# A change to a kernel

A Trainium2 kernel in raw Bass. Each change is traced through the code before it is run; then its result is given, and at the end why.

## The inputs

From the reference program:

~~~python
D_MODEL = 1024
BATCH = 1
SEQ = 512
DEPTH = 2
DEC_BATCH = 8
DEC_SEQ = 1
PAST_LEN = 4096
PAGE_SIZE = 128
MLA_HEADS = 8
Q_RANK = 384
KV_RANK = 256
NOPE_DIM = 64
ROPE_DIM = 32
V_DIM = 64
MLA_WIDTH = MLA_HEADS * V_DIM
ROPE_THETA = 10000.0
Q_BLOCK = 128
GMLP_GROUPS = 8
GMLP_CHUNK = 128
GMLP_WIDTH = 512
GMLP_GDIM = GMLP_WIDTH // GMLP_GROUPS
GLA_HEADS = 4
GLA_DK = 64
GLA_DV = 128
GLA_KW = GLA_HEADS * GLA_DK
GLA_VW = GLA_HEADS * GLA_DV
GLA_GATE_RANK = 16
GLA_TAU = 16.0
GLA_CHUNK = 64
N_BRANCH = 3
D_FF = ((8 * D_MODEL // 3 + 255) // 256) * 256
IN_SPLITS = (Q_RANK, KV_RANK, ROPE_DIM, GMLP_WIDTH, GMLP_WIDTH, GLA_KW, GLA_KW, GLA_VW,
             GLA_GATE_RANK, GLA_VW, N_BRANCH * D_MODEL)
D_IN = sum(IN_SPLITS)
kernel_name = 'hybrid_mla_gmlp_gla_decoder_step'
~~~

The reference program's inputs, by name, type and shape:

~~~text
x_prompt: float32 [1, 512, 1024]
x_sample: float32 [8, 1, 1024]
cache_ckv: float32 [2, 320, 128, 256]
cache_krope: float32 [2, 320, 128, 32]
state_gla: float32 [2, 8, 4, 64, 128]
page_table: int32 [8, 32]
g_mix: float32 [2, 1024]
w_in: float32 [2, 1024, 6320]
g_q: float32 [2, 384]
w_uq: float32 [2, 384, 8, 96]
g_kv: float32 [2, 256]
w_uk: float32 [2, 256, 8, 64]
w_uv: float32 [2, 256, 8, 64]
g_v: float32 [2, 512]
b_v: float32 [2, 512]
w_s: float32 [2, 8, 128, 128]
b_s: float32 [2, 8, 128]
w_a2: float32 [2, 16, 256]
b_a: float32 [2, 256]
g_gla: float32 [2, 128]
w_pa: float32 [2, 512, 1024]
w_pb: float32 [2, 512, 1024]
w_pc: float32 [2, 512, 1024]
w_o: float32 [2, 1024, 1024]
g_ffn: float32 [2, 1024]
w_gu: float32 [2, 1024, 5632]
w_down: float32 [2, 2816, 1024]
g_final: float32 [1024]
~~~

## The kernel

This version passes the check below. Parts that the changes do not touch are left out, as marked.

~~~python
import numpy as np
from contextlib import ExitStack
import concourse.bass as bass
from concourse import mybir
F32, F32R, BF16, I32 = mybir.dt.float32, mybir.dt.float32r, mybir.dt.bfloat16, mybir.dt.int32
ALU, ACT, AX = mybir.AluOpType, mybir.ActivationFunctionType, mybir.AxisListType
D, TP, TS, DEPTH, DEC = 1024, 512, 8, 2, 8
T, HT = TP + TS, (TP + TS) // 2
KD = D // 128
PAGE, NPG = 128, 32
H, QR, KVR, NOPE, ROPE = 8, 384, 256, 64, 32
GW, GH, GV = 512, 4, 128
DFF = 2816
KF = DFF // 128
C_Q, C_KV, C_KR, C_U, C_V = 0, 384, 640, 672, 1184
C_GQ, C_GK, C_GV, C_GA, C_GG, C_GATE = 1696, 1952, 2208, 2720, 2736, 3248
SC = float((NOPE + ROPE) ** -0.5)
NEG = -1e30
LEVELS = [16, 8, 4, 2, 1, 32, 64]
POFF = {3: 0, 0: 512, 2: 640, 1: 1024}
# ... lines 21 to 30 stand in the diff
    pos = np.concatenate([np.arange(TP), np.full(TS, NPG * PAGE)]).astype(np.float32)
    inv = np.power(np.float32(10000.0), -np.arange(16, dtype=np.float32) * np.float32(2.0) / np.float32(32.0)).astype(np.float32)
    ang = (pos[None, :] * inv[:, None]).astype(np.float32)
    cos, sin = np.cos(ang), np.sin(ang)
    cos2, sin2 = np.concatenate([cos, cos]), np.concatenate([-sin, sin])
    one = np.ones((64, T), np.float32)
    rot = np.concatenate([one, cos2, sin2, cos2, sin2, one, cos2, cos2, cos2, cos2, sin2, sin2, sin2, sin2])
    rot = rot.reshape(4, 128, T).transpose(1, 0, 2).reshape(128, 4 * T)
    i = np.arange(128)
    ident = np.eye(128)
    neg = np.where(i[None, :] <= i[:, None], 0.0, NEG)
    tri = (i[:, None] <= i[None, :]).astype(np.float32)
    row, col = i[:, None] % 32, np.arange(32)[None, :]
    lev = [(row // L + 1 == col // L) & (col // L % 2 == 1) for L in LEVELS[:5]] + [row == col]
    lev = np.stack(lev, 1).reshape(128, -1)
    fold = np.zeros((128, 2, 4, ROPE))
    for d in range(32):
        for half in (0, 32):
            fold[64 + half + d, 0, :, d] = 1.0
            fold[half + d, 1, :, d] = 1.0
    new = np.full((128, 8), NEG)
    pick = np.zeros((128, 2))
    for p in range(128):
# ... lines 54 to 69 left out
def host_slab(name, v, l):
# ... lines 71 to 77 left out
    if name == "uv":
        return rows(v["w_uv"], 0, 2, block(0, 512))
# ... lines 80 to 110 left out
def nk_of(name):
# ... lines 112 to 115 left out
    return {"q": 3, "P": 4}.get(name[0], 8)
def slab_columns(name):
    return nk_of(name) * (512 if name == "uv" else 128)
def laid_out(v):
    v = {n: (x.reshape(DEPTH, x.shape[1], -1) if n in ("w_uq", "w_uk", "w_uv") else x) for n, x in v.items()}
# ... lines 121 to 126 left out
    out["wpack"] = np.stack([np.concatenate([host_slab(n, v, l) for n, _ in slabs], axis=1) for l in range(DEPTH)])
    pages = v["cache_ckv"].shape[1]
    latent = v["cache_ckv"].reshape(DEPTH, pages, PAGE, 2, 128).transpose(0, 1, 4, 3, 2).reshape(DEPTH, pages, 128, 2 * PAGE)
    roped = v["cache_krope"].reshape(DEPTH, pages, 4, PAGE // 4, ROPE).transpose(0, 1, 2, 4, 3).reshape(DEPTH, pages, 128, PAGE // 4)
# ... lines 131 to 137 left out
    out["w_a2"] = np.concatenate([v["w_a2"].reshape(DEPTH, -1, 256), v["b_a"].reshape(DEPTH, 1, 256)], axis=1)
    for n in ("state_gla", "w_uv"):
        out[n] = v[n]
    return out
class Signals:
# ... lines 143 to 153 left out
    def mark(self, key, event=None, by=1):
        sem = self.sem(key)
        self.count[key] += by
        self.last = (key, self.count[key])
        if event is not None:
            layer = -1 if event.split()[0] in ("raw", "whi", "wlo") else self.layer
            assert (layer, event) not in self.at, event
            self.at[layer, event] = self.last
        return sem, by
    def same(self, event, other):
        self.at[self.layer, event] = self.at[self.layer, other]
    def upto(self, event, layer=None):
        if not self.known:
            return self.sem("pages_loaded"), 16
        layer = self.layer if layer is None else layer
        key, value = self.known[layer, event] if (layer, event) in self.known else self.known[-1, event]
        return self.sem(key), value
# ... lines 171 to 173 left out
def plan():
    groups, slabs, narrow = [], [], set()
    def lin(*names):
        for n in names:
            groups.append(n)
            slabs.append((n, n))
    lin("ckv0")
    groups.append("n1")
    lin("ckv1", "krA")
    groups.append("nkv")
    lin("krB", "cq0", "cq1", "cq2")
    groups.extend(["nq", "v01", "v23", "smpT"])
    slabs.append(("uv", "v23"))
    def key(j):
        groups.append(f"k{j}")
        slabs.append((f"uk{j}", f"k{j}"))
    def scores(h):
        groups.extend([f"s{h}a", f"s{h}b"])
    lin("v0", "q0", "q1")
    key(0)
    lin("v1")
    scores(0)
    lin("q2", "v2")
    for h in range(8):
        if h < 7:
            scores(h + 1)
        if h:
            groups.append(f"o{h - 1}")
        groups.append(f"pt{h}a")
        if h in PROMPT_FILLERS:
            lin(PROMPT_FILLERS[h])
        else:
            groups.extend({4: ["bm"], 5: ["ql"], 7: ["bv", "Sn"]}[h])
        groups.append(f"pt{h}b")
        if h % 2 == 0 and h < 6:
            key((h + 2) // 2)
        if h + 3 < 8:
            lin(f"q{h + 3}")
    groups.append("o7")
# ... lines 213 to 219 stand in the diff
            groups.extend([f"mx{i}" for i in range(4)])
    groups.extend(["at", "as"])
    lin("g10")
    groups.extend(["pn", "pt0n", "O"])
    for c in range(8):
        if c < 7:
            groups.append(f"pt{c + 1}n")
        if c == 2:
            groups.append("bb")
        lin(f"P1{c}")
        lin(f"g1{c + 1}" if c < 7 else "g00")
    narrow.update(groups[wide:])
    groups.extend(["Vt0", "Vt1", "D0", "D1", "Ot"])
    between = (["oh", "Ks0", "g01"], ["P00", "Us0"], ["Ks1", "g02", "os0"], ["P01", "Us1"], ["g03", "os1"], ["P02"], ["g04"])
    for n, names in enumerate(between):
        groups.extend([f"L{2 * n}", f"L{2 * n + 1}"])
        for name in names:
            (lin if name[0] in "gP" else groups.append)(name)
    groups.extend(["Kt0", "Kt1"])
    lin("P03")
    groups.extend(["U0", "U1"])
    lin("g05")
    groups.append("oc0")
    lin("P04")
    groups.extend(["no00", "no01", "oc1"])
    lin("g06")
    groups.extend(["no10", "no11"])
# ... lines 247 to 252 left out
    for f in range(KF):
        lin(f"gt{f}")
        if f == 0:
            groups.append("n2")
        lin(f"up{f}")
    for m in range(8):
        groups.append(f"dn{m}")
        slabs.extend((f"dn{m}{i}", f"dn{m}") for i in range(3))
    return groups, slabs, narrow
def prompt_banks(g):
# ... lines 263 to 265 left out
    if len(g) == 2 and g[1].isdigit():
        return {"v": [3, 4], "u": [3, 4], "q": [6, 7], "k": [2], "o": [5]}.get(g[0])
# ... lines 268 to 272 left out
def places(groups, narrow):
    at, before, held, turn = {}, {}, {}, 0
    first, used = {}, [-3, -3, -2, -2, -4, -4, -1, -1]
    for n, g in enumerate(groups):
        if prompt_banks(g):
            banks = prompt_banks(g)
        elif g[0] == "K" and g[1].isdigit():
# ... lines 280 to 301 left out
        before[g] = sorted({held[b] for b in banks if b in held}, key=groups.index)
        first[g] = [b for b in banks if b not in held]
        held.update({b: g for b in banks})
    return at, before, {g: sorted({held[b] for b in banks}, key=groups.index) for g, banks in first.items()}
# ... lines 306 to 320 left out
def trunk(nc, a, known):
    groups, slabs, narrow = plan()
    first_bank, before, ahead = places(groups, narrow)
    si = {n: i for i, (n, _) in enumerate(slabs)}
    NS = len(slabs)
    stack = ExitStack()
    with stack:
        S = Signals(nc, stack, known)
        mark, upto, own = S.mark, S.upto, S.own
        cursor = [(nc.sbuf_base + 31) // 32 * 32]
        top = [0]
        def sb(name, shape, dt=F32):
            size = int(np.prod(shape[1:])) * mybir.dt.size(dt)
            t = nc.alloc_sbuf_tensor_at(name, shape, dt, offset=cursor[0])
            cursor[0] += (size + 31) // 32 * 32
            top[0] = max(top[0], cursor[0])
            return t
# ... lines 338 to 342 left out
        cursor[0] = raw_at
# ... lines 344 to 361 left out
        cursor[0] = x_at
        brh[1], brl[1] = sb("hbh", [128, 4, T], F32R), sb("hbl", [128, 4, T], F32R)
        cursor[0] = x_at
        brh[0], brl[0] = sb("hah", [128, 4, T], F32R), sb("hal", [128, 4, T], F32R)
        cursor[0] = fixed
        oah, oal = sb("oah", [128, 4, TP], F32R), sb("oal", [128, 4, TP], F32R)
        mix_at = fixed + 16640
        cursor[0] = mix_at
        macc = sb("macc", [128, KD, T])
        after_acc = cursor[0]
        cursor[0] = mix_at
# ... lines 373 to 378 left out
        assert cursor[0] <= after_acc
        cursor[0] = after_acc
# ... lines 381 to 391 left out
        after_queries = cursor[0]
# ... lines 393 to 396 left out
        after_heads = cursor[0]
        vh, vl = sb("vh", [128, 4, 512], F32R), sb("vl", [128, 4, 512], F32R)
        PTh = sb("PTh", [128, 1280], F32R)
        PTl = sb("PTl", [128, 1280], F32R)
        mx = [sb(f"mx{i}", [128, 4]) for i in range(2)]
        nmx = [sb(f"nmx{i}", [128, 4]) for i in range(2)]
        rsum = [sb(f"rsum{i}", [128, 4]) for i in range(2)]
        rrec = [sb(f"rrec{i}", [128, 4]) for i in range(2)]
        P = [P0, P1]
        tail_at = cursor[0]
        cursor[0] = mix_at
        wukT = sb("wukT", [128, 4, 2, 128])
        cursor[0] = mix_at + 6240
        vtok = sb("vtok", [128, 4, 512])
        assert cursor[0] <= after_acc
        cursor[0] = tail_at
        wsT = sb("wsT", [128, 8, 128])
        bsb, w00 = sb("bsb", [128, 4, 128]), sb("w00", [128, 4])
        cursor[0] = tail_at
        gsig = [sb(f"gsig{i}", [128, T]) for i in range(2)]
        gtmp = sb("gtmp", [128, T])
        sn8, kn = sb("sn8", [128, DEC]), sb("kn", [128, 3, DEC])
        cursor[0] = sample_at
        wuvf = sb("wuvf", [128, 2, 512])
        Oacc, OT = sb("Oacc", [128, KVR]), sb("OT", [128, 2, 128])
        assert cursor[0] <= queries_at
# ... lines 423 to 437 stand in the diff
        efs, ebl = sb("efs", [128, 2, TS]), sb("ebl", [128, 2, 4])
        mxs, lc = sb("mxs", [128, 9]), sb("lc", [128, 9])
        nms, rec = sb("nms", [128, 2]), sb("rec", [128, 4])
        wa2 = sb("wa2", [17, 256])
        zsm = sb("zsm", [128, 2, 2 * TS])
        assert cursor[0] <= tail_at, (cursor[0], tail_at)
        cursor[0] = fixed
        gqs = [sb(f"gq{i}", [128, T]) for i in range(2)]
        gks = [sb(f"gk{i}", [128, T]) for i in range(2)]
        gvs = [sb(f"gv{i}", [128, 2, T]) for i in range(2)]
        assert cursor[0] <= mix_at
        cursor[0] = after_acc
        brh[2], brl[2] = sb("hch", [128, 4, T], F32R), sb("hcl", [128, 4, T], F32R)
        after_c = cursor[0]
        cursor[0] = sq_at
        ztok, stok = sb("ztok", [128, 4, 256]), sb("stok", [128, 4, 256])
        assert cursor[0] <= var_at
        cursor[0] = sq_at
        kvs = sb("kvs", [8, 3, 128])
        cursor[0] = var_at
        bts = [sb(f"bt{p}", [128, TP]) for p in range(2)]
        assert cursor[0] <= var_at + 4160
        cursor[0] = queries_at
        S0, S1 = sb("S0", [128, DEC, 128]), sb("S1", [128, DEC, 128])
        assert cursor[0] <= after_c
        cursor[0] = after_c
        Vts = [sb(f"Vt{p}", [128, 4, 2, 128]) for p in range(2)]
        cursor[0] += 2 * 4096
        kbts = [sb(f"kbt{p}", [128, 4, 128]) for p in range(2)]
        assert cursor[0] <= after_ring
        cursor[0] -= 2 * 4096 + 2 * 2048
        Vsel = sb("Vsel", [8, 2, DEC, 128])
        cursor[0] -= 2 * 4096
        ATs = [sb(f"AT{p}", [128, 2, 4, 128]) for p in range(2)]
        cursor[0] = after_ring
        dds = [sb(f"dd{i}", [128, TP]) for i in range(3)]
        zzs = [sb(f"zz{i}", [128, TP]) for i in range(4)]
        ATd = [sb(f"ATd{p}", [128, 2, 4, 32]) for p in range(2)]
        assert cursor[0] <= after_ring + 16384
        cursor[0] -= 4096 + 2048
        hv, hr = [var, sb("hv1", [128, T])], [rs0, sb("hr1", [128, T])]
        cursor[0] = after_ring + 16384
        Salls = [sb("Sall0", [128, 5, 128])]
        cursor[0] = after_ring
        Salls.append(sb("Sall1", [128, 5, 128]))
        cursor[0] = mix_at
        mh = sb("mh", [128, KD, T], F32R)
        cursor[0] = after_c
        ml = sb("ml", [128, KD, T], F32R)
        cursor[0] = fixed
        fh, fl = sb("fh", [128, KF, T], F32R), sb("fl", [128, KF, T], F32R)
        fsig = [sb(f"fsig{i}", [128, T]) for i in range(2)]
        assert top[0] <= nc.sbuf_usable_end, (top[0], nc.sbuf_usable_end)
        PS = stack.enter_context(nc.psum_tensor("PS", [128, 8, 512], F32))
        def bank(g, b=0):
            return PS[:, first_bank[g] + b, :]
        def pair(g, n=HT):
            s = first_bank[g]
            return PS[:, s:s + 2, 0:n]
        def halves(ap):
            return ap.rearrange("p (a b) -> p a b", a=2)
        def rows(w, l, k0, nk, c0, m):
            return w[bass.ds(l, 1), k0 * 128:(k0 + nk) * 128, c0:c0 + m].rearrange("a (k p) m -> p (a k) m", p=128)
        slab_at = np.concatenate([[0], np.cumsum([slab_columns(n) for n, _ in slabs])]).tolist()
        def slab(name, hi):
            nk = nk_of(name)
            i, n = S.layer * NS + si[name], slab_columns(name)
            return (wh[i % W_RING][:, 0:n] if hi else wl[i % RAW_RING][:, 0:n]).rearrange("p (k m) -> p k m", k=nk)
        def wait_slab_used(eng, who, i):
# ... lines 507 to 509 left out
            eng.wait_ge(*upto(f"pe {last}" if is_last else f"read {name}", l))
        def load_slab(act, g):
# ... lines 512 to 514 left out
            act.dma_start(raw[g % RAW_RING][:, 0:n], a["wpack"][bass.ds(l, 1), :, slab_at[i]:slab_at[i] + n].rearrange("a p m -> p (a m)")).then_inc(*mark(f"raw_loaded{g % RAW_RING}", f"raw {g}", 16))
# ... lines 516 to 523 left out
        def _(dve):
# ... lines 525 to 557 left out
            def normed(n, src, gain, dh, dl, prefix, place=None):
                pend = []
                for k in range(n):
# ... lines 561 to 566 left out
                    pend.append((k, y))
                    if len(pend) == 2:
                        kk, yy = pend.pop(0)
                        lo(f"{prefix}{kk}", [(dl[:, kk, :], yy, dh[:, kk, :])])
                for kk, yy in pend:
                    lo(f"{prefix}{kk}", [(dl[:, kk, :], yy, dh[:, kk, :])])
# ... lines 573 to 583 left out
            dve.wait_ge(*upto("ld ident"))
            dve.wait_ge(*own())
            dve.tensor_copy(identb[:, :], ident[:, :]).then_inc(*mark("setup_step"))
            dve.wait_ge(*upto("ld gains", 0))
# ... lines 588 to 598 left out
            dve.tensor_scalar(ptab[:, :], ptab[:, :], 0, pool_pages - 1, ALU.max, ALU.min).then_inc(*mark("setup_step", "pages clamped"))
            dve.wait_ge(*upto("ld neg"))
            dve.tensor_copy(negb[:, :], P0[:, 0:128]).then_inc(*mark("setup_step", "negb"))
            dve.wait_ge(*upto("ld new"))
            dve.wait_ge(*own())
            for l in range(DEPTH):
# ... lines 605 to 614 left out
                dve.wait_ge(*upto("ld rot"))
# ... lines 616 to 654 left out
                def keys(j):
                    weights(si[f"uk{j}"])
                    lo(f"k{j}", [(kxl[0][0:64, :], bank(f"k{j}")[0:64, :], kxh[0][0:64, :]),
                                 (kxl[1][64:128, :], bank(f"k{j}")[64:128, :], kxh[1][64:128, :])])
# ... lines 659 to 688 left out
                def output(h):
                    r = slice(64 * (h % 2), 64 * (h % 2) + 64)
                    lo(f"o{h}", [(oal[r, h // 2, :], bank(f"o{h}")[r, :], oah[r, h // 2, :])])
# ... lines 692 to 698 left out
                def latent_queries():
                    dve.wait_ge(*upto("pe q7"))
                    dve.wait_ge(*upto("pe k3"))
                    dve.memset(qlz[:, :, :, :], 0.0).then_inc(*mark("dve_step"))
                    dve.wait_ge(*own())
                    dve.wait_ge(*upto("pe ql"))
                    for e in range(2):
                        for kk in range(6):
                            r, of = (slice(0, 128), e) if kk < 2 else (slice(32 * (kk - 2), 32 * (kk - 2) + 32), 1 - e)
                            src = bank("ql", of)[r, 32 * min(kk, 2):32 * min(kk, 2) + 32].rearrange("p (m b) -> p b m", m=4)
                            for g in range(2):
                                ins = dve.tensor_copy(qlz[r, kk, 4 * g:4 * g + 4, 8 * g + e:8 * g + 8:2], src[:, 4 * g:4 * g + 4, :])
# ... lines 711 to 714 left out
                keys(0)
# ... lines 716 to 720 left out
                for h in range(8):
# ... lines 722 to 739 left out
                    if h % 2 == 0 and h < 6:
                        keys((h + 2) // 2)
                    if h + 3 < 8:
                        queries(h + 3)
                dve.wait_ge(*upto("ld ws"))
# ... lines 745 to 754 left out
                def key_maximum(n):
                    dve.wait_ge(*upto(f"free K{n}"))
                    dve.tensor_reduce(mxs[:, n:n + 1], scs[:, 512 * n:512 * n + 512], AX.X, ALU.max).then_inc(*mark("dve_evac", f"max K{n}"))
                def spatial():
                    dve.wait_ge(*upto("u scaled"))
                    pend = []
                    for i in range(4):
# ... lines 762 to 771 left out
                        pend.append((i, y))
# ... lines 773 to 776 left out
                for n, name in enumerate(KEY_FILLERS):
# ... lines 778 to 785 left out
                    elif name[:2] == "gq":
                        dve.wait_ge(*upto("ha kept"))
                        dve.wait_ge(*upto(f"pe {name}"))
                        dve.scalar_tensor_tensor(halves(gqs[int(name[2])][:, :]), pair(name), 0.125, halves(rs[:, :]), ALU.mult, ALU.mult).then_inc(*mark("dve_evac", f"free {name}"))
                    else:
                        if name == "gk0":
                            dve.wait_ge(*upto("ha kept"))
# ... lines 793 to 865 left out
                evac("pn", pTn[:, :], bank("pn")[0:8, 0:128])
                evac("pt0n", pT[0][:, :, :].rearrange("p a b -> p (a b)"), bank("pt0n"))
                for c in range(8):
                    if c:
                        gate(1, c)
                    if c < 7:
                        if c:
                            dve.wait_ge(*upto(f"read V{8 * c - 1}"))
                        evac(f"pt{c + 1}n", pT[(c + 1) % 2][:, :, :].rearrange("p a b -> p (a b)"), bank(f"pt{c + 1}n"))
# ... lines 875 to 910 left out
                def sample_output():
# ... lines 912 to 917 left out
                    dve.wait_ge(*upto("ha back"))
# ... lines 919 to 1033 left out
                ys.append(head_output(1, 1))
# ... lines 1035 to 1093 left out
                for m in range(8):
# ... lines 1095 to 1099 left out
                    if l + 1 < DEPTH:
                        if m == 0:
                            dve.wait_ge(*upto("ld gains", l + 1))
# ... lines 1103 to 1122 left out
        def _(act):
# ... lines 1124 to 1176 left out
            for l in range(DEPTH):
# ... lines 1178 to 1227 left out
                def output(h):
                    r = slice(64 * (h % 2), 64 * (h % 2) + 64)
                    hi(f"o{h}", [(oah[r, h // 2, :], bank(f"o{h}")[r, :])], [f"pe o{h}"])
# ... lines 1231 to 1235 left out
                act.wait_ge(*upto("x kept"))
# ... lines 1237 to 1266 left out
                S.same("act uf", "free u3")
                output(7)
                def key_scores(n):
                    act.wait_ge(*upto(f"pe K{n}"))
                    act.activation(scs[:, 512 * n:512 * n + 512], bank(f"K{n}"), ACT.Copy).then_inc(*mark("act_evac", f"free K{n}"))
# ... lines 1272 to 1281 left out
                for n, name in enumerate(KEY_FILLERS):
# ... lines 1283 to 1386 left out
                for n in range(7):
# ... lines 1388 to 1391 left out
                    if n == 0:
                        act.wait_ge(*upto("ha back"))
# ... lines 1394 to 1482 left out
        def _(pe):
# ... lines 1484 to 1486 left out
            def begin(g):
                assert groups[done_groups[0]] == g, (g, groups[done_groups[0]])
# ... lines 1489 to 1498 left out
            def linear(g, parts, xh, xl, c0=0, full=T, ready=None):
                begin(g)
                total = sum(nk_of(n) for n in parts)
                k0 = 0
                for n in parts:
# ... lines 1504 to 1515 left out
                    if n != parts[-1]:
                        ins.then_inc(*mark("slab_read", f"read {n}"))
                ins.then_inc(*mark("group_ready", f"pe {g}"))
            nsq = [0]
            def add_square(g, first, last):
# ... lines 1521 to 1525 left out
                if last:
                    ins.then_inc(*mark("group_ready", f"pe {g}"))
                    S.same(f"sq used {i}", f"pe {g}")
# ... lines 1529 to 1549 left out
            for l in range(DEPTH):
# ... lines 1551 to 1584 left out
                pe.wait_ge(*upto("ld ident"))
# ... lines 1586 to 1635 left out
                def latent_queries():
                    begin("ql")
                    pe.wait_ge(*upto("ld wukT"))
                    pe.wait_ge(*upto("qs 7"))
                    for m in range(4):
                        for kk in range(2):
                            for e in range(2):
                                r = slice(64 * e, 64 * e + 64)
                                out = bank("ql", e)[:, 32 * kk + 8 * m:32 * kk + 8 * m + 8]
                                ins = pe.matmul(out, wukT[r, m, kk, :], qsf[r, 2 * m + e, :], start=True, stop=True)
# ... lines 1646 to 1650 left out
                def new_scores():
# ... lines 1652 to 1654 left out
                    for g in range(2):
                        for kk in range(3):
                            for bj in range(4):
                                ins = pe.matmul(bank("Sn")[32 * bj:32 * bj + 32, 0:8], qlz[:, kk, 4 * g + bj, :], kn[:, kk, :],
                                                start=(g, kk) == (0, 0), stop=(g, kk) == (1, 2))
# ... lines 1660 to 1672 left out
                branch_b("v2")
                for h in range(8):
                    if h < 7:
                        scores(h + 1)
                    if h:
                        pv(h - 1)
                    turn_probs(h, "a")
                    if h in PROMPT_FILLERS:
                        branch_b(PROMPT_FILLERS[h])
                    elif h == 4:
                        begin("bm")
                        pe.wait_ge(*upto("v summed"))
                        for b in range(2):
                            ins = pe.matmul(bank("bm", b)[:, 0:HT], ones[:, :], sq[0][:, HT * b:HT * b + HT], start=True, stop=True)
                        ins.then_inc(*mark("group_ready", "pe bm"))
                    elif h == 5:
                        latent_queries()
                    else:
                        sums("bv", 4)
                        new_scores()
                    turn_probs(h, "b")
                    if h % 2 == 0 and h < 6:
                        key((h + 2) // 2)
# ... lines 1696 to 1721 stand in the diff
                    for q in range(4):
                        ins = turn(bank(f"pt{c}n")[:, 128 * q:128 * q + 128], scs[:, 512 * c + 128 * q:512 * c + 128 * q + 128])
                    ins.then_inc(*mark("group_ready", f"pe pt{c}n"))
                def values(col):
                    c = col // 4
                    pe.wait_ge(*upto(f"free pt{c}n"))
                    for g in range(2):
                        u = 2 * col + g
                        pe.wait_ge(*upto(f"values {u}"))
                        for bj in range(4):
                            r = slice(32 * bj, 32 * bj + 32)
                            ins = pe.matmul(bank("O")[r, 256 * g:256 * g + 256], pT[c % 2][:, col % 4, r],
                                            vpg[u % V_SLOTS][:, bj, :], start=False, stop=u == 63)
                        if u < 63:
                            ins.then_inc(*mark("values_read", f"read V{u}"))
                    if col == 31:
                        ins.then_inc(*mark("group_ready", "pe O"))
                def turn_values():
                    for k, g in enumerate(("vt01", "vt23")):
                        begin(g)
                        if k == 0:
                            pe.wait_ge(*upto("vn"))
                        for b in range(2):
                            for i in range(4):
                                c = 128 * (2 * k + b)
                                ins = turn(bank(g, b)[:, 128 * i:128 * i + 128], vf[:, i, c:c + 128])
                        ins.then_inc(*mark("group_ready", f"pe {g}"))
                def mix_tokens():
                    pe.wait_ge(*upto("wsT"))
                    pe.wait_ge(*upto("free vt23"))
                    for i in range(4):
                        begin(f"mx{i}")
                        for e in range(2):
                            r = slice(64 * e, 64 * e + 64)
                            for c in range(4):
                                ins = pe.matmul(bank(f"mx{i}")[r, 128 * c:128 * c + 128],
# ... lines 1758 to 1764 stand in the diff
                    for k in range(8):
                        for b in range(2):
                            c = slice(HT * b, HT * b + HT)
                            ins = passes(bank(name, b)[:, 0:HT], [slab(name, True)[:, k, :], slab(name, False)[:, k, :]],
# ... lines 1769 to 1778 stand in the diff
                        mix_tokens()
                begin("at")
                pe.wait_ge(*upto("free ga"))
                pe.wait_ge(*upto("ld wa2"))
                for c in range(4):
                    ins = pe.matmul(bank("at", c // 2)[:, 256 * (c % 2):256 * (c % 2) + 256], ga[:, 128 * c:128 * c + 128], wa2[:, :], start=True, stop=True)
                ins.then_inc(*mark("group_ready", "pe at"))
                begin("as")
                for p in range(2):
                    ins = pe.matmul(bank("as")[:, 8 * p:8 * p + 8], wa2[:, 128 * p:128 * p + 128], ga[:, TP:T], start=True, stop=True)
                ins.then_inc(*mark("group_ready", "pe as"))
                linear("g10", ["g10"], hh, hl)
                begin("pn")
                pe.wait_ge(*upto("exps n"))
                turn(bank("pn")[0:8, 0:128], sn8[:, :]).then_inc(*mark("group_ready", "pe pn"))
                turn_scores(0)
                begin("O")
                pe.wait_ge(*upto("free pn"))
                for bj in range(4):
                    r = slice(32 * bj, 32 * bj + 32)
                    pe.matmul(bank("O")[r, :].rearrange("p (g r) -> p g r", g=2), pTn[:, r],
                              smp[:, 0:256].unsqueeze(1).broadcast_to([8, 2, 256]), start=True, stop=False)
                for c in range(8):
# ... lines 1802 to 1826 left out
                def sample_output():
                    begin("oh")
                    pe.wait_ge(*upto("free Ot"))
                    pe.wait_ge(*upto("ld wuvf"))
                    for h in range(8):
                        for k in range(2):
                            x = OT[:, k, :].rearrange("p (j r) -> p r j", j=4)[:, h:16:8, :]
                            ins = pe.matmul(bank("oh")[:, 8 * h:8 * h + 8].rearrange("p (g j) -> p g j", g=2),
                                            wuvf[:, k, 128 * (h // 2):128 * (h // 2) + 128], x, start=k == 0, stop=k == 1)
# ... lines 1836 to 1975 left out
            for held in sorted({g for g in groups if first_bank[g] in (6, 7)}, key=groups.index)[-1:]:
# ... lines 1977 to 1979 left out
        def _(sp):
            S.last = None
            S.enter(-1)
            sp.dma_start(ident[:, :], a["c_ident"]).then_inc(*mark("ident_loaded", "ld ident", 16))
            S.enter(0)
            sp.dma_start(gn[:, :], a["gains"][0:1, :, :].rearrange("a p c -> p (a c)")).then_inc(*mark("gains_loaded", "ld gains", 16))
# ... lines 1986 to 1988 left out
            sp.dma_start(P0[:, 0:128], a["c_neg"]).then_inc(*mark("neg_loaded", "ld neg", 16))
# ... lines 1990 to 1992 left out
            sp.dma_start(newm[:, :], a["c_new"]).then_inc(*mark("new_loaded", "ld new", 16))
            for l in range(DEPTH):
                S.enter(l)
                if l:
                    sp.wait_ge(*upto("y f7", l - 1))
                    sp.dma_start(gn[:, :], a["gains"][bass.ds(l, 1), :, :].rearrange("a p c -> p (a c)")).then_inc(*mark("gains_loaded", "ld gains", 16))
                    sp.wait_ge(*upto("pe dn7", l - 1))
                sp.dma_start(rot[:, :, :], a["c_rot"][:, 0:2 * T].rearrange("p (a t) -> p a t", a=2)).then_inc(*mark("rot_loaded", None, 16))
                sp.dma_start(rotk[:, :, :], a["c_rot"][:, 2 * T:4 * T].rearrange("p (a t) -> p a t", a=2)).then_inc(*mark("rot_loaded", "ld rot", 16))
                if l:
                    sp.wait_ge(*upto("free dn7", l - 1))
                else:
                    for k in range(8):
                        sp.wait_ge(*upto(f"x in {k}"))
                sp.dma_start(a["x_keep"], xT[:, :, :]).then_inc(*mark("x_kept", "x kept", 16))
                sp.dma_start(wsT[:, :, :], a["w_sT"][bass.ds(l, 1), :, :, :].rearrange("a s g t -> s (a g) t")).then_inc(*mark("ws_loaded", None, 16))
                sp.dma_start(bsb[:, :, :], a["spatial"][bass.ds(l, 1), :, 0:512].rearrange("a p (g t) -> p (a g) t", g=4)).then_inc(*mark("ws_loaded", None, 16))
                sp.dma_start(w00[:, :], a["spatial"][bass.ds(l, 1), :, 512:516].rearrange("a p c -> p (a c)")).then_inc(*mark("ws_loaded", "ld ws", 16))
                sp.wait_ge(*upto("y ckvn1"))
                sp.dma_start(a["new_ckv_prompt"][bass.ds(l, 1), :, :, :].rearrange("a p k t -> p (a k) t"), ckvf[:, :, 0:TP]).then_inc(*mark("ckv_stored", "out ckv", 16))
                sp.wait_ge(*upto("krot"))
                sp.dma_start(a["new_krope_prompt"][bass.ds(l, 1), :, :].rearrange("a p t -> p (a t)"), krot[0:32, 0:TP]).then_inc(*mark("kr_stored", "out kr", 16))
                sp.wait_ge(*upto("free smpT"))
                sp.dma_start(a["new_ckv_sample"][bass.ds(l, 1), :, 0, :].rearrange("a b r -> b (a r)"), smp[:, 0:256]).then_inc(*mark("smp_stored", None, 16))
                sp.dma_start(a["new_krope_sample"][bass.ds(l, 1), :, 0, :].rearrange("a b r -> b (a r)"), smp[:, 256:288]).then_inc(*mark("smp_stored", "out smp", 16))
                sp.wait_ge(*upto("out ckv"))
                sp.wait_ge(*upto("out kr"))
                sp.wait_ge(*upto("lo krot"))
                sp.wait_ge(*upto("kn"))
                sp.dma_start(wukT[:, :, :, :], a["w_ukT"][bass.ds(l, 1), :, :].rearrange("a p (m k c) -> p (a m) k c", k=2, m=4)).then_inc(*mark("wuk_loaded", None, 16))
                sp.dma_start(fold[:, :, :], a["c_fold"].rearrange("p (a b) -> p a b", a=2)).then_inc(*mark("wuk_loaded", "ld wukT", 16))
                sp.wait_ge(*upto("pe q7"))
                sp.wait_ge(*upto("pe k3"))
# ... lines 2026 to 2047 stand in the diff
                for i in range(16):
# ... lines 2049 to 2055 stand in the diff
                                *mark(f"values_loaded{u % V_SLOTS}", f"values {u}" if bj == 3 else None, 16))
                sp.dma_start(S0[:, :, :], a["state_gla"][bass.ds(l, 1), :, 0:2, :, :].rearrange("a b h k v -> (a h k) b v")).then_inc(*mark("s0_loaded", "S0 0", 16))
                sp.wait_ge(*upto("pe P17"))
                sp.dma_start(brh[0][:, :, 0:TP].bitcast(F32), a["ha_high"]).then_inc(*mark("ha_back", None, 16))
                sp.dma_start(brl[0][:, :, 0:TP].bitcast(F32), a["ha_low"]).then_inc(*mark("ha_back", "ha back", 16))
                for p in range(2):
                    sp.wait_ge(*upto(f"free Us{p}"))
                    sp.dma_start(a["new_gla_sample"][bass.ds(l, 1), :, 2 * p:2 * p + 2, :, :].rearrange("a b h k v -> (a h k) b v"), S1[:, :, :]).then_inc(*mark("gla_s_stored", f"out S1 {p}", 16))
                    if p == 0:
                        sp.dma_start(S0[:, :, :], a["state_gla"][bass.ds(l, 1), :, 2:4, :, :].rearrange("a b h k v -> (a h k) b v")).then_inc(*mark("s0_loaded", "S0 1", 16))
                for p in range(2):
                    sp.wait_ge(*upto(f"free U{p}"))
                    sp.dma_start(a["new_gla_prompt"][bass.ds(l, 1), 0, 2 * p:2 * p + 2, :, :].rearrange("a h k v -> (a h k) v"), Salls[p][:, 4, :]).then_inc(*mark("gla_stored", f"out Sall {p}", 16))
                sp.wait_ge(*upto("pe P07"))
                sp.dma_start(xT[:, :, :], a["x_keep"]).then_inc(*mark("x_back", "x back", 16))
                sp.wait_ge(*upto("out smp"))
                sp.wait_ge(*upto("out vs"))
                sp.wait_ge(*upto("out S1 1"))
                sp.wait_ge(*upto("out Sall 1"))
            for k in range(8):
                sp.wait_ge(S.sem("end_y"), k + 1)
                sp.dma_start(a["y_t"][:, k, :], xT[:, k, :]).then_inc(S.sem("y_stored"), 16)
            sp.wait_ge(S.sem("y_stored"), 128)
        @block.gpsimd
        def _(pool):
            S.enter(-1)
            pool.wait_ge(*upto("pages clamped"))
            for l in range(DEPTH):
                S.enter(l)
                S.last = None
                pool.wait_ge(*upto("pe nq"))
                pool.wait_ge(*upto("root n1"))
                for k in range(4):
                    pool.wait_ge(*upto(f"free v{k}"))
                    pool.tensor_tensor(vf[:, k, :], vf[:, k, :], rs[:, :], ALU.mult).then_inc(*mark("pool_step"))
                    if k == 0:
                        continue
                    pool.wait_ge(*own())
                    pool.tensor_tensor(sq[0][:, :], vf[:, 0, :] if k == 1 else sq[0][:, :], vf[:, k, :], ALU.add).then_inc(*mark("pool_step", "v summed" if k == 3 else None))
                pool.wait_ge(*upto("pe q7"))
# ... lines 2096 to 2116 stand in the diff
                                *mark(f"values_too_loaded{u % V_SLOTS}", f"values {u}" if bj == 3 else None, 16))
                for p in range(2):
                    pool.wait_ge(*upto(f"free Ks{p}"))
                    if p:
                        pool.wait_ge(*upto("pe Us0"))
                    for e in range(2):
                        ins = pool.tensor_tensor(Vsel[:, e, :, :],
                                                 kvs[:, 1 + e, :].unsqueeze(1).broadcast_to([8, 8, 128]),
                                                 ident[0:8, 0:8].unsqueeze(2).broadcast_to([8, 8, 128]), ALU.mult)
                    ins.then_inc(*mark("sample_values", f"Vsel {p}"))
                pool.wait_ge(*upto("pe Us1"))
                for p in range(2):
                    ins = pool.memset(ATs[p][:, :, :, :], 0.0)
                ins.then_inc(*mark("blocks_cleared", "AT empty"))
                pool.wait_ge(*upto("values 63"))
    return S.at
_INS = ["x_prompt", "x_sample", "cache_ckv", "cache_krope", "state_gla", "page_table", "g_mix", "w_in", "g_q", "w_uq",
        "g_kv", "w_uk", "w_uv", "g_v", "b_v", "w_s", "b_s", "w_a2", "b_a", "g_gla", "w_pa", "w_pb", "w_pc", "w_o",
        "g_ffn", "w_gu", "w_down", "g_final"]
_OUTS = [("y_t", (128, KD, T)), ("new_ckv_prompt", (DEPTH, 128, 2, TP)), ("new_krope_prompt", (DEPTH, ROPE, TP)),
         ("new_gla_prompt", (DEPTH, 1, GH, 64, GV)), ("new_ckv_sample", (DEPTH, DEC, 1, KVR)),
         ("new_krope_sample", (DEPTH, DEC, 1, ROPE)), ("new_gla_sample", (DEPTH, DEC, GH, 64, GV)),
         ("new_gmlp_v_sample", (DEPTH, 128, 4, DEC))]
def kernel(**inputs):
# ... lines 2141 to 2150 left out
    for _ in range(2):
# ... lines 2152 to 2156 left out
        for n in ("ha_high", "ha_low"):
# ... lines 2158 to 2161 left out
    o = {n: _np.asarray(r.results[0][f"out_{n}"]) for n, _ in _OUTS}
# ... lines 2163 to 2168 left out
~~~

## The check

Each version is built for the chip and then run in the instruction-level simulator with its race detector on. The run must end, and the outputs must be finite and agree with the reference within bounds. A version can fail by a data race, a semaphore race, a deadlock, NaN or inf, wrong values, a read of memory that it has not written, or a refusal by the build. The simulator fills memory that was never written with NaN and refuses most reads of bytes that still belong to an earlier tile.

## Change 1, to the kernel above

~~~diff
--- before.py
+++ after.py
@@ -21,10 +21,11 @@
 TOFF = {0: 0, 1: 512, 3: 896, 2: 1024}
 G_MIX, G_Q, G_KV, G_V, B_V, B_A, G_GLA, G_FFN, G_FIN = 0, 8, 11, 13, 17, 21, 23, 24, 32
 RAW_RING, W_RING, AHEAD = 5, 3, 2
-K_SLOTS, V_SLOTS = 5, 6
+K_SLOTS, V_SLOTS = 3, 6
 KCOL = 2 * PAGE + PAGE * ROPE // 128
 KEY_FILLERS = ("ga", "gq0", "gk0", "gv00", "gv01", "gq1", "gk1", "gv10", "gv11", "gg00", "gg01", "gg10", "gg11")
-KEY_UNITS = {1: 1, 3: 1, 5: 1, 7: 2}
+KEY_STEPS = [(3, 7) if n % 2 == 0 else (2, 5, 7) for n in range(len(KEY_FILLERS))]
+KEY_START = [sum(len(s) for s in KEY_STEPS[:n]) for n in range(len(KEY_FILLERS) + 1)]
 KEYS_DONE = {1: 0, 3: 1, 4: 2, 6: 3, 7: 4, 9: 5, 11: 6, 12: 7}
 PROMPT_FILLERS = {0: "v3", 1: "u0", 2: "u1", 3: "u2", 6: "u3"}
 def constants():
@@ -213,7 +214,7 @@
     wide = len(groups)
     for n, name in enumerate(KEY_FILLERS):
         lin(name)
-        groups.extend(f"K{u // 8}" for u in range(5 * n, min(5 * n + 5, 64)) if u % 8 == 0)
+        groups.extend(f"K{w // 4}" for w in range(KEY_START[n], KEY_START[n + 1]) if w % 4 == 0)
         if n == 2:
             groups.extend(["vt01", "vt23"])
         if n == 4:
@@ -423,15 +424,17 @@
         cursor[0] = queries_at
         qlz = sb("qlz", [128, 6, DEC, 32])
         ring_at = cursor[0]
-        kpg = [sb(f"kpg{i}", [128, 4, KCOL]) for i in range(K_SLOTS)]
-        assert ring_at + 3 * 4 * 4 * KCOL <= after_queries and cursor[0] <= after_heads
+        kpg = [sb(f"kpg{i}", [128, 4, 2, KCOL]) for i in range(K_SLOTS)]
+        after_ring = cursor[0]
+        assert ring_at + 4 * 8 * KCOL <= after_queries and cursor[0] <= after_heads
         cursor[0] = ring_at
         vpg = [sb(f"vpg{i}", [128, 4, KVR]) for i in range(V_SLOTS)]
-        after_ring = cursor[0]
+        pT = [sb("pT0", [128, 4, 128])]
+        pTn = sb("pTn", [8, 128])
+        assert cursor[0] <= after_ring
         cursor[0] = after_ring
         scs = sb("scs", [128, NPG * PAGE])
-        pT = [sb(f"pT{i}", [128, 4, 128]) for i in range(2)]
-        pTn = sb("pTn", [8, 128])
+        pT.append(sb("pT1", [128, 4, 128]))
         ysm = sb("ysm", [128, 4, TS])
         sgs = [sb(f"sg{i}", [128, 2, T]) for i in range(2)]
         ga = sb("ga", [17, T])
@@ -1696,26 +1699,27 @@
                     if h + 3 < 8:
                         query(h + 3)
                 pv(7)
-                def keys(u):
-                    col, g = u // 2, u % 2
-                    n = col // 4
-                    if u % 8 == 0:
+                def keys(w):
+                    g, n = w % 2, w // 4
+                    if w % 4 == 0:
                         begin(f"K{n}")
-                    out = bank(f"K{n}")[:, 128 * (col % 4):128 * (col % 4) + 128]
-                    pe.wait_ge(*upto(f"keys {u}"))
+                    c = 256 * (w // 2 % 2)
+                    out = bank(f"K{n}")[:, c:c + 256].rearrange("p (a c) -> p a c", a=2)
+                    pages = kpg[w % K_SLOTS]
+                    pe.wait_ge(*upto(f"keys {w}"))
                     for kk in range(2):
                         for bj in range(4):
-                            ins = pe.matmul(out[32 * bj:32 * bj + 32, :], qlz[:, kk, 4 * g + bj, :],
-                                            kpg[u % K_SLOTS][:, bj, PAGE * kk:PAGE * kk + PAGE], start=(g, kk) == (0, 0), stop=False)
+                            ins = pe.matmul(out[32 * bj:32 * bj + 32, :, :], qlz[:, kk, 4 * g + bj, :],
+                                            pages[:, bj, :, PAGE * kk:PAGE * kk + PAGE], start=(g, kk) == (0, 0), stop=False)
                     for t in range(4):
                         for bj in range(4):
-                            ins = pe.matmul(out[32 * bj:32 * bj + 32, 32 * t:32 * t + 32], qlz[:, 2 + t, 4 * g + bj, :],
-                                            kpg[u % K_SLOTS][:, bj, 2 * PAGE:KCOL], start=False, stop=(g, t) == (1, 3))
-                    if u % 8 < 7:
-                        ins.then_inc(*mark("keys_read", f"read K{u}"))
+                            ins = pe.matmul(out[32 * bj:32 * bj + 32, :, 32 * t:32 * t + 32], qlz[:, 2 + t, 4 * g + bj, :],
+                                            pages[:, bj, :, 2 * PAGE:KCOL], start=False, stop=(g, t) == (1, 3))
+                    if w % 4 < 3:
+                        ins.then_inc(*mark("keys_read", f"read K{w}"))
                     else:
                         ins.then_inc(*mark("group_ready", f"pe K{n}"))
-                        S.same(f"read K{u}", f"pe K{n}")
+                        S.same(f"read K{w}", f"pe K{n}")
                 def turn_scores(c):
                     begin(f"pt{c}n")
                     pe.wait_ge(*upto(f"exps {c}"))
@@ -1758,7 +1762,6 @@
                                                 vtok[:, c, 128 * i + 64 * e:128 * i + 64 * e + 64], wsT[:, 2 * i + e, :],
                                                 start=True, stop=True)
                         ins.then_inc(*mark("group_ready", f"pe mx{i}"))
-                unit = 0
                 for n, name in enumerate(KEY_FILLERS):
                     begin(name)
                     pe.wait_ge(*upto(f"wlo {l * NS + si[name]}"))
@@ -1769,10 +1772,8 @@
                                          [hh[:, k, c], hl[:, k, c]], k, k == 0, k == 7)
                         if k == 7:
                             ins.then_inc(*mark("group_ready", f"pe {name}"))
-                        for _ in range(KEY_UNITS.get(k, 0)):
-                            if unit < 64:
-                                keys(unit)
-                                unit += 1
+                        if k in KEY_STEPS[n]:
+                            keys(KEY_START[n] + KEY_STEPS[n].index(k))
                     if n == 2:
                         turn_values()
                     if n == 4:
@@ -2026,22 +2027,22 @@
                 sp.wait_ge(*upto("pages clamped"))
                 for i in range(16):
                     numbers = page_numbers(mybir.EngineType.SP, 2 * i)
+                    w = 2 * i
+                    if i == 1:
+                        sp.wait_ge(*upto("pe s7b"))
+                    if i == 2:
+                        sp.wait_ge(*upto("lo o7"))
+                        sp.dma_start(wa2[:, :], a["w_a2"][bass.ds(l, 1), :, :].rearrange("a r c -> r (a c)")).then_inc(*mark("wa2_loaded", "ld wa2", 16))
+                        sp.dma_start(a["ha_high"], oah[:, :, :].bitcast(F32)).then_inc(*mark("ha_kept", None, 16))
+                        sp.dma_start(a["ha_low"], oal[:, :, :].bitcast(F32)).then_inc(*mark("ha_kept", "ha kept", 16))
+                        sp.dma_start(wuvf[:, :, :], a["w_uv"][bass.ds(l, 1), :, :].rearrange("a (k p) m -> p (a k) m", p=128)).then_inc(*mark("wuvf_loaded", "ld wuvf", 16))
+                    if w >= K_SLOTS:
+                        sp.wait_ge(*upto(f"read K{w - K_SLOTS}"))
                     for q in range(2):
-                        u = 4 * i + 2 * q
-                        if u == 4:
-                            sp.wait_ge(*upto("pe s7b"))
-                        if u == 6:
-                            sp.wait_ge(*upto("lo o7"))
-                            sp.dma_start(wa2[:, :], a["w_a2"][bass.ds(l, 1), :, :].rearrange("a r c -> r (a c)")).then_inc(*mark("wa2_loaded", "ld wa2", 16))
-                            sp.dma_start(a["ha_high"], oah[:, :, :].bitcast(F32)).then_inc(*mark("ha_kept", None, 16))
-                            sp.dma_start(a["ha_low"], oal[:, :, :].bitcast(F32)).then_inc(*mark("ha_kept", "ha kept", 16))
-                            sp.dma_start(wuvf[:, :, :], a["w_uv"][bass.ds(l, 1), :, :].rearrange("a (k p) m -> p (a k) m", p=128)).then_inc(*mark("wuvf_loaded", "ld wuvf", 16))
-                        if u >= K_SLOTS:
-                            sp.wait_ge(*upto(f"read K{u - K_SLOTS}"))
                         for bj in range(4):
-                            sp.dma_start(kpg[u % K_SLOTS][:, bj, :],
+                            sp.dma_start(kpg[w % K_SLOTS][:, bj, q, :],
                                          a["cache_keys"][bass.ds(l, 1), bass.ds(numbers[4 * q + bj], 1), :, :].rearrange("a n p c -> p (a n c)")).then_inc(
-                                *mark(f"keys_loaded{u % K_SLOTS}", f"keys {u}" if bj == 3 else None, 16))
+                                *mark(f"keys_loaded{w % K_SLOTS}", f"keys {w}" if q and bj == 3 else None, 16))
                     if i == 5:
                         sp.wait_ge(*upto("vn"))
                         sp.dma_start(a["new_gmlp_v_sample"][bass.ds(l, 1), :, :, :].rearrange("a p k b -> p (a k) b"), vf[:, :, TP:T]).then_inc(*mark("vs_stored", "out vs", 16))
@@ -2049,7 +2050,7 @@
                     numbers = page_numbers(mybir.EngineType.SP, 2 * i)
                     for q in range(2):
                         u = 4 * i + 2 * q
-                        sp.wait_ge(*upto({0: "read K60", 2: "read K62", 4: "read K63"}[u] if u < V_SLOTS else f"read V{u - V_SLOTS}"))
+                        sp.wait_ge(*upto({0: "read K30", 2: "read K31", 4: "read K31"}[u] if u < V_SLOTS else f"read V{u - V_SLOTS}"))
                         for bj in range(4):
                             sp.dma_start(vpg[u % V_SLOTS][:, bj, :],
                                          a["cache_vals"][bass.ds(l, 1), bass.ds(numbers[4 * q + bj], 1), :, :].rearrange("a n p r -> p (a n r)")).then_inc(
@@ -2096,21 +2097,21 @@
                 pool.wait_ge(*upto("pe k3"))
                 for i in range(16):
                     numbers = page_numbers(mybir.EngineType.Pool, 2 * i + 1)
+                    w = 2 * i + 1
+                    if i == 0:
+                        pool.wait_ge(*upto("pe s7b"))
+                    if w >= K_SLOTS:
+                        pool.wait_ge(*upto(f"read K{w - K_SLOTS}"))
                     for q in range(2):
-                        u = 4 * i + 2 * q + 1
-                        if u == 3:
-                            pool.wait_ge(*upto("pe s7b"))
-                        if u >= K_SLOTS:
-                            pool.wait_ge(*upto(f"read K{u - K_SLOTS}"))
                         for bj in range(4):
-                            pool.dma_start(kpg[u % K_SLOTS][:, bj, :],
+                            pool.dma_start(kpg[w % K_SLOTS][:, bj, q, :],
                                            a["cache_keys"][bass.ds(l, 1), bass.ds(numbers[4 * q + bj], 1), :, :].rearrange("a n p c -> p (a n c)")).then_inc(
-                                *mark(f"keys_too_loaded{u % K_SLOTS}", f"keys {u}" if bj == 3 else None, 16))
+                                *mark(f"keys_too_loaded{w % K_SLOTS}", f"keys {w}" if q and bj == 3 else None, 16))
                 for i in range(16):
                     numbers = page_numbers(mybir.EngineType.Pool, 2 * i + 1)
                     for q in range(2):
                         u = 4 * i + 2 * q + 1
-                        pool.wait_ge(*upto({1: "read K61", 3: "read K63", 5: "read K63"}[u] if u < V_SLOTS else f"read V{u - V_SLOTS}"))
+                        pool.wait_ge(*upto({1: "read K30", 3: "read K31", 5: "read K31"}[u] if u < V_SLOTS else f"read V{u - V_SLOTS}"))
                         for bj in range(4):
                             pool.dma_start(vpg[u % V_SLOTS][:, bj, :],
                                            a["cache_vals"][bass.ds(l, 1), bass.ds(numbers[4 * q + bj], 1), :, :].rearrange("a n p r -> p (a n r)")).then_inc(
~~~

### Trace

1. Hunks in order.
   - Constants: `K_SLOTS` 5 to 3; `KEY_UNITS` becomes `KEY_STEPS`/`KEY_START`.
   - `plan`: positions of groups `K0`..`K7`.
   - Layout: `kpg` gets a page-pair dimension, `after_ring` moves, `pT0` and `pTn` go behind `vpg`, `pT1` stays behind `scs`.
   - PE `keys(w)`: 256-column outputs, events `keys w`, `read K w`.
   - Filler loop: the counter `unit` goes.
   - SP and Pool: key loads by `w`, semaphores `keys_loaded{w % 3}` and `keys_too_loaded{w % 3}`; the first waits of the value ring.

2. Schedule. Even fillers have 2 steps, odd ones 3: 7*2 + 6*3 = 32 units. `KEY_START` = 0,2,5,7,10,12,15,17,20,22,25,27,30,32. Does `KEYS_DONE` still hold? `K{n}` ends at w=4n+3: w=3 in filler 1, 7 in 3, 11 in 4, 15 in 6, 19 in 7, 23 in 9, 27 in 11, 31 in 12. This equals `{1: 0, 3: 1, 4: 2, 6: 3, 7: 4, 9: 5, 11: 6, 12: 7}`. Plan and PE both open a K group at `w % 4 == 0`, after the filler's own `begin`, so `assert groups[done_groups[0]] == g` sees the same order.

3. Page to column. SP i=3 has w=6, page q. The old unit was u=12+2q, col=6+q, columns 256+128q of bank K1. Now n=6//4=1, c=256*(3%2)=256, `a`=q: the same place. The moving operand is `[128, 2, 128]`, 256 columns, and for the rope `[128, 2, 32]` into `[32, 2, 32]`. All stay within one 2 KiB bank.

4. PSUM flags. Units w=0,1 accumulate columns 0..255, and w=2,3 columns 256..511. The start at w=2 clears bits of the whole bank × quadrant, as the Trainium skill's PSUM page states. Does it break an open sum? w=1 has issued its last addition to columns 0..255, and matmuls complete in program order. Only bits are cleared, not data, and columns 256..511 then overwrite and accumulate. Closed by `start=(g, kk) == (0, 0)` with w order g=0, g=1.

5. Key ring loads. One slot is 4*2*288*4 = 9216 bytes, the ring 27648. Slot 0 is the only one that must lie below `after_queries`, and it is loaded behind `pe q7` and `pe k3`. Slot 1 (Pool, w=1) and slot 2 (SP, w=2) are both behind `pe s7b`. Later w waits `read K{w-3}`: w=3 on K0, w=4 on K1, w=31 on K28. Each load puts 8*16 = 128 on its own semaphore, and `keys w` is marked at the eighth DMA. w=0 and w=6 share `keys_loaded0`, but w=6 is issued after `read K3`, which is after K0's full count was waited for. No increments mix.

6. Deadlock? `ha kept` is needed by the DVE's `gq0` evacuation. SP issues it at i=2 before waiting on `read K1`, and its own condition `lo o7` belongs to the earlier phase. K1 begins after K0 ended in filler 1. No circle shows.

7. Value ring. `vpg` slots are 4096 bytes. u=0 and u=1 cover 0..8191, inside key slot 0, last read by w=30: `read K30`. u=2 covers 8192..12287, crossing into slot 1, last w=31: `read K31`. u=3, 4 and 5 also wait for K31, and K31 completes after K29, the last user of slot 2. Safe.

8. `pT0` and `pTn`. Relative to `ring_at`: `vpg` ends at 24576, `pT0` at 26624, `pTn` at 27136, below 27648. They overlie key slot 2. Their writers follow `pe pn` and `pe pt0n`, which PE issues after all keys. `pT0` does not touch a value slot. Closed.

9. Space. `scs` onward starts at 27648: 27648+16384+2048 = 46080, before 24576+16384+4096+512 = 45568. Everything from `ysm` on moves up 512 bytes, against `assert cursor[0] <= tail_at`. The positions behind `tail_at`, and `after_heads`, depend on omitted lines, so neither total can be formed. A refusal is possible but not shown.

10. Who else uses `after_ring`? `dds`, `zzs`, `ATd` and `hv1`/`hr1` fill exactly 16384 bytes over `scs`, whose scores are dead by then. `Sall1` also lies there. `Sall0` is at `cursor[0] = after_ring + 16384`, `[128, 5, 128]`, 2560 bytes. What lies under it?
   - Before: `pT0` 0..2047, `pT1` 2048..4095, `pTn` 4096..4607. All 2560 bytes fell on dead probability buffers.
   - After: `pT1` 0..2047, `ysm` (4*8*4 = 128 bytes) 2048..2175, `sgs[0]` from 2176.
   So `Sall0[:, 4, :]`, bytes 2048..2559, covers all of `ysm` and the first 384 bytes of `sgs[0]`, that is 96 fp32 of `sgs[0][:, 0, :]`. No assert guards this.

11. Is `sgs[0]` live at that time? It has shape `[128, 2, T]` per pair, filled from `gg00` and `gg01` among the key fillers. By name and shape it is the output gate of GLA pair 0, which a head output needs after the norms `no00`/`no01`. The plan puts `U0`, `U1` before `oc0`, and `no00`, `no01` after `oc0`. `Sall0[:, 4, :]` is the final state, stored after `free U0`. Thus the final state is written before head (0,0) is gated. The lines that use `sgs` are omitted, so this lifetime is inferred from the group order.

12. Form of failure. State update and head output both appear to be evacuation work; `head_output` is in the DVE block. The state write to those bytes comes long after the gate write and, if also on the DVE, in program order ahead of the gate read. The bytes are initialised, finite state values. The gate for tokens 0..95 of the first head becomes state data: finite but wrong. If another engine wrote the state, the order might be missing and a race would show first; the printed lines do not say. `ysm`, a sample buffer, is probably consumed before.

13. Weighing. Steps 2 to 8 close the scheduling, semaphores, PSUM flags and ring reuse. The fault met is step 10: `Sall0` over `sgs[0]`, certain in address and very likely in lifetime. Behind it come an unordered pair across engines, then the 512-byte growth. The forecast is wrong values in the GLA branch output of the prompt tokens.

Verdict before the run: it gives wrong values (chance of passing: 13 in 100).

### Result

The version read memory that it had not written, or went out of bounds.

~~~text
RuntimeError: Attempt to read data for sbuf tensor sg0_152 (id: 109) accessed memory that's potentially conflicting with
  - Sall0_196 (line 335, 
~~~

## Trying a fix

Step 10 found it: the message's sg0_152 is `sgs[0]`, read where Sall0_196 conflicts; line 335 belongs to Sall0, and the text is cut there. `Sall0` must follow the dead buffers: `pT0` and `pTn` measure 2048+512, its exact 2560 bytes. This also frees `ysm`.

~~~diff
--- before.py
+++ after.py
@@ -430,4 +430,5 @@
         cursor[0] = ring_at
         vpg = [sb(f"vpg{i}", [128, 4, KVR]) for i in range(V_SLOTS)]
+        probs_at = cursor[0]
         pT = [sb("pT0", [128, 4, 128])]
         pTn = sb("pTn", [8, 128])
@@ -468,5 +469,5 @@
         cursor[0] += 2 * 4096
         kbts = [sb(f"kbt{p}", [128, 4, 128]) for p in range(2)]
-        assert cursor[0] <= after_ring
+        assert cursor[0] <= probs_at
         cursor[0] -= 2 * 4096 + 2 * 2048
         Vsel = sb("Vsel", [8, 2, DEC, 128])
@@ -480,6 +481,7 @@
         cursor[0] -= 4096 + 2048
         hv, hr = [var, sb("hv1", [128, T])], [rs0, sb("hr1", [128, T])]
-        cursor[0] = after_ring + 16384
+        cursor[0] = probs_at
         Salls = [sb("Sall0", [128, 5, 128])]
+        assert cursor[0] <= after_ring
         cursor[0] = after_ring
         Salls.append(sb("Sall1", [128, 5, 128]))
~~~

`Sall0` now ends at ring offset 27136, below `after_ring`, clear of `ysm` and `sgs[0]`. The tightened `kbts` assert uses the old ring end, 24576, which the original satisfied. `pTn` and `pT0` are read before the old overlay's `pT1`, so its ordering likely still suffices. Left are the state store against an earlier `fl` write, and any fault hidden behind this one. Chance of passing: 84 in 100.

The patched version passed the check.

The run confirms the new place of `Sall0` and both asserts; the patched version was not run on a chip. The patch cures the fault: the state no longer shares bytes with `ysm` or `sgs[0]`. It gives up no part of the change and adds no wait. The worry about the state store and `fl` rested on left-out lines; no fault showed there.

## Why change 1 failed

The deciding rule is the check's: it refuses most reads through one tile of bytes that now belong to another tile. Before the change `ysm` and `sgs[0]` were clear of `Sall0`, because 4096 bytes of `pT` and 512 of `pTn` stood behind `scs`, all dead by then.

A chip would likely be harmed too: the plan puts `U0` before `no00`, so the final state in `Sall0[:, 4, :]` would overwrite gate values still needed. The lines using `sgs` are left out.

The trace in hindsight. Step 10 had the right bytes. Steps 12 and 13 went wrong in turning them into an outcome: "The bytes are initialised, finite state values" led to wrong values. That asks what a chip would compute and assumes that the simulator lets the read through. The check's text says that it "refuses most reads of bytes that still belong to an earlier tile", and `sgs[0]` and `Sall0` are separate allocations laid over each other by `sb`. The refused read stops the run before any output is compared, and that could be foreseen.

Step 12's other possibility, a race between engines, was not what the run reported. Step 9's possible refusal did not occur: the run got as far as a simulated read, and the 512-byte growth stays in the patched version. The deciding sums of steps 9 and 10 hold: 46080 against 45568, and 384 bytes or 96 fp32 columns of `sgs[0][:, 0, :]`.

To carry over. When a change moves buffers out of a region, recompute every later tile placed there by a bare offset such as `after_ring + 16384`, and list which live tiles it now covers. If a covered tile is read afterwards under its own name without being rewritten first, forecast this checker's refusal before wrong values, since it refuses most such reads.
